# A change to a kernel

A Trainium2 kernel in Tile. Each change is traced through the code before it is run; then its result is given, and at the end why.

## The inputs

From the reference program:

~~~python
D_MODEL = 1024
BATCH = 1
SEQ = 1024
DEPTH = 1
M_HEADS = 4
M_QK = 128
M_V = 256
M_CHUNK = 128
A_HEADS = 8
A_DH = 64
A_DV = 2 * A_DH
Q_BLOCK = 128
ROPE_THETA = 10000.0
D_FF = 2816
CONV_W = 3
EPS = 1e-6
M_QK_W = M_HEADS * M_QK
M_V_W = M_HEADS * M_V
N_GATE = 4 * M_HEADS
A_QK_W = A_HEADS * 2 * A_DH
A_V_W = A_HEADS * A_DV
SPLITS = (M_QK_W, M_QK_W, M_V_W, M_V_W, N_GATE, A_QK_W, A_QK_W, A_V_W, D_MODEL, D_MODEL)
D_IN = sum(SPLITS)
kernel_name = "hybrid_mlstm_diffattn_convffn_encoder"
_first_inputs = setup_inputs
_narrow_inputs = setup_inputs
~~~

The reference program's inputs, by name, type and shape:

~~~text
x: float32 [1, 1024, 1024]
norm1: float32 [1, 1024]
w_in: float32 [1, 1024, 8208]
gate_bias: float32 [1, 16]
m_out_norm: float32 [1, 1024]
q_norm: float32 [1, 64]
k_norm: float32 [1, 64]
lam_q1: float32 [1, 64]
lam_k1: float32 [1, 64]
lam_q2: float32 [1, 64]
lam_k2: float32 [1, 64]
a_out_norm: float32 [1, 128]
p_a: float32 [1, 1024, 1024]
p_b: float32 [1, 1024, 1024]
w_o: float32 [1, 1024, 1024]
norm2: float32 [1, 1024]
w_up: float32 [1, 1024, 5632]
conv_w: float32 [1, 3, 1, 5632]
conv_b: float32 [1, 5632]
w_down: float32 [1, 2816, 1024]
~~~

## The kernel

This version passes the check below. Parts that the changes do not touch are left out, as marked.

~~~python
from contextlib import ExitStack
import numpy as np
import concourse.bass as bass
import concourse.tile as tile
from concourse import mybir
from concourse.masks import make_identity
from concourse._compat import with_exitstack
F32 = mybir.dt.float32
F32R = mybir.dt.float32r
AF = mybir.ActivationFunctionType
ALU = mybir.AluOpType
AX = mybir.AxisListType
PSUM = bass.MemoryType.PSUM
DRAM = bass.MemoryType.DRAM
P = 128
S = 1024
D = 1024
KT = D // P
NB = S // P
MH, MQK, MV = 4, 128, 256
AH, DH, DV = 8, 64, 128
DFF = 2816
NFF = DFF // P
EPS = 1e-6
LAM_INIT = 0.2
O_MQ, O_MK, O_MV, O_MO, O_MG = 0, 512, 1024, 2048, 3072
# ... lines 27 to 33 stand in the diff
    def __init__(self, nc, tc, ctx, I):
        self.nc, self.tc, self.I = nc, tc, I
        self.wp = ctx.enter_context(tc.tile_pool(name="wp", bufs=1))
# ... lines 37 to 43 stand in the diff
    def psum(self, ctx, small, nbig=2):
        self.nbig = nbig
        self.pp = ctx.enter_context(self.tc.tile_pool(name=self.nm("pp"), bufs=1, space=PSUM, reuse_waits="tile"))
        self.sm = small
    def big(self, dt=F32):
        return self.pp.tile([P, 1024], dt, tag="big", bufs=self.nbig, name=self.nm("big"))
    def small(self, dt=F32, tag="sm"):
        return self.pp.tile([P, 512], dt, tag=tag, bufs=self.sm[tag], name=self.nm(tag))
    def split(self, hi, lo, src, lo_eng=None):
        self.nc.scalar.copy(hi, src)
# ... lines 54 to 64 stand in the diff
        gr = []
        for g in range(2):
            loads, off = [], 0
            for s in srcs:
                n = s.shape[-1]
                loads.append((
                    lambda r, o=off, n=n: r.rearrange("p (k c) -> p k c", k=4)[:, :, o:o + n],
                    s[g * 512:(g + 1) * 512].rearrange("(k p) c -> p k c", p=P)))
                off += n
            hi, lo = self.wgran(loads, lo_eng)
            gr.append((hi.rearrange("p (k c) -> p k c", k=4), lo.rearrange("p (k c) -> p k c", k=4)))
        return lambda k: (gr[k // 4][0][:, k % 4], gr[k // 4][1][:, k % 4])
    def mm3(self, ps, a, b, start, stop):
        mm = self.nc.tensor.matmul
        mm(ps, a[0], b[0], start=start, stop=False)
        mm(ps, a[0], b[1], start=False, stop=False)
        mm(ps, a[1], b[0], start=False, stop=stop)
    def proj_cm(self, ps, w, c0, x, half):
        for _ in self.proj_cm_g(ps, w, c0, x, half):
            pass
    def proj_cm_g(self, ps, w, c0, x, half):
        t = slice(half * 512, half * 512 + 512)
        for k in range(KT):
            wh, wl = w(k)
            self.mm3(ps, (wh[:, c0:c0 + P], wl[:, c0:c0 + P]),
                     (x[0][k][:, t], x[1][k][:, t]), k == 0, k == KT - 1)
            if k % 2 == 1:
                yield
    def proj_tm(self, ps, w, x, blk):
        for _ in self.proj_tm_g(ps, w, x, blk):
            pass
# ... lines 96 to 101 left out
    def gate_w(self, gg):
        if gg not in self.gst and gg < 8:
            off = (O_GA, O_GB)[gg // 4] + (gg % 4) * 256
            self.gst[gg] = self.load_w([self.I["w_in"][0][:, off:off + 256]], self.nc.gpsimd)
    def gates(self, count, pool, ahead=False):
        for _ in range(count):
            n = self.ng
            if n >= 32:
                return
            self.ng += 1
            m, half, gidx = (n // 2) % 8, n % 2, n // 16
            self.gate_w(n // 4)
            if ahead and n % 4 == 2:
# ... lines 115 to 149 stand in the diff
    R = 36
    with tc.tile_pool(name="ml", bufs=1, reuse_waits="tile") as mp, ExitStack() as es:
        K.psum(es, {"pj": 2, "cr": 4}, 1)
        def row(tag="rA", bufs=None):
            return mp.tile([R, 1024], F32, tag="r4", bufs=9, name=K.nm("row"))
        def c8(name):
            return mp.tile([R, 8], F32, tag=name, name=name)
# ... lines 157 to 171 stand in the diff
                for j in range(4):
# ... lines 173 to 192 stand in the diff
        V.memset(rb, 0.0)
        for j, (src, dst) in enumerate(((0, 0), (8, 32), (4, 64), (12, 96))):
            A.copy(gwh[:, :, dst:dst + 4], graw[:, :, src:src + 4])
            V.tensor_tensor(gwl[:, :, dst:dst + 4], graw[:, :, src:src + 4],
                            gwh[:, :, dst:dst + 4].bitcast(F32), op=ALU.subtract)
            p0 = dst % 64
            nc.sync.dma_start(rb[p0:p0 + 4, j // 2:j // 2 + 1],
                              gate_bias[src:src + 4].rearrange("(p o) -> p o", o=1))
        gi, gf = row(), row()
        for half in range(2):
            ps = K.small(tag="pj")
            K.proj_cm(ps, lambda k: (gwh[:, k], gwl[:, k]), 0, xn, half)
            t = slice(half * 512, half * 512 + 512)
# ... lines 206 to 218 left out
        A.activation(e, e, AF.Exp, scale=-1.0)
        A.activation(e, e, AF.Ln, bias=1.0)
        V.scalar_tensor_tensor(gf, gf, 0.0, e, op0=ALU.min, op1=ALU.subtract)
# ... lines 222 to 224 left out
        g, me, mn, mpv, ml = c8("g8"), c8("me8"), c8("mn8"), c8("mp8"), c8("ml8")
        for t_ in (g, me, mn, mpv):
# ... lines 227 to 232 left out
        V.tensor_tensor(gi, gi, b, op=ALU.subtract)
# ... lines 234 to 239 left out
        V.tensor_tensor(ml, g, me, op=ALU.add)
# ... lines 241 to 245 left out
        V.tensor_tensor(gm, g, mn, op=ALU.subtract)
        V.tensor_tensor(a1, gm, mpv, op=ALU.add)
# ... lines 248 to 251 left out
        V.tensor_tensor(ch(nu), ch(M), b8(mpv), op=ALU.max)
# ... lines 253 to 259 left out
        V.tensor_tensor(ch(iw), b8(mpv), ch(nu), op=ALU.subtract)
        A.activation(iw, iw, AF.Exp)
        G.dma_start(iw_d, iw)
        V.tensor_tensor(e2, b, nu, op=ALU.add)
        A.activation(e2, e2, AF.Exp, scale=-1.0)
        V.tensor_tensor(ch(e1), ch(c), b8(gm), op=ALU.add)
        A.activation(e1, e1, AF.Exp)
        cols = []
        for nme, r_ in (("cT", c), ("e1T", e1), ("e2T", e2)):
# ... lines 269 to 271 left out
            t_ = mp.tile([P, 8, R], F32, tag=nme, name=nme)
# ... lines 273 to 276 left out
        for d in range(2):
            src = a1_d[32 * d:32 * d + 4, :].rearrange("r c -> (r c)").rearrange("(o n) -> o n", o=1)
# ... lines 279 to 288 left out
        def core(h, qT, kT, kt, va):
# ... lines 290 to 296 left out
                pm = mp.tile([P, 1024], F32, tag="r4", bufs=9, name=K.nm("pm"))
# ... lines 298 to 305 left out
                qs = mp.tile([P, 1024], F32, tag="r4", bufs=9, name=K.nm("qs"))
                G.dma_start(qs, bc(iw_d[rr:rr + 1, :], [P, 1024]))
                G.tensor_tensor(qs, qT, qs, op=ALU.mult)
                kw = mp.tile([P, 8, P], F32, tag="r4", bufs=9, name=K.nm("kw"))
# ... lines 310 to 341 left out
            ss = mp.tile([P, 16], F32, tag="mss", bufs=2, name=K.nm("mss"))
            junk = mp.tile([P, MV], F32, tag="mjunk", bufs=1, name=K.nm("mjunk"))
# ... lines 344 to 361 left out
        for h in range(MH):
            hs = core(h, *cur)
            t1 = ogate(h)
            if h + 1 < MH:
                cur = project(h + 1)
# ... lines 367 to 370 left out
def attention(K, xn, hb_d):
    nc, tc, I = K.nc, K.tc, K.I
    w_in = I["w_in"][0]
    V, G, A, T = nc.vector, nc.gpsimd, nc.scalar, nc.tensor
    with tc.tile_pool(name="at", bufs=1, reuse_waits="tile") as ap, ExitStack() as es:
        K.psum(es, {"pj": 1, "po": 1, "pt": 2})
        aon = ap.tile([P, 1], F32, tag="aon", name="aon")
        nc.sync.dma_start(aon, I["a_out_norm"][0].rearrange("(p o) -> p o", o=1))
        V.tensor_scalar(aon, aon, 1.0 - LAM_INIT, None, op0=ALU.mult)
        lq = ap.tile([P, 4, DH], F32, tag="gq", name="lq")
        for j, nme in enumerate(("lam_q1", "lam_k1", "lam_q2", "lam_k2")):
            nc.sync.dma_start(lq[:, j, :], bc(I[nme], [P, DH]))
        lam = ap.tile([P, 4], F32, tag="lam", name="lam")
        for j in range(2):
            V.tensor_tensor(lq[:, 2 * j, :], lq[:, 2 * j, :], lq[:, 2 * j + 1, :], op=ALU.mult)
            V.tensor_reduce(lam[:, j:j + 1], lq[:, 2 * j, :], op=ALU.add, axis=AX.X)
        A.activation(lam[:, 0:2], lam[:, 0:2], AF.Exp)
# ... lines 388 to 396 stand in the diff
            nc.sync.dma_start(gq[:, 1, c_, :], bc(I["k_norm"], [P, DH]))
        V.tensor_scalar(gq[:, 0], gq[:, 0], DH ** -0.5, None, op0=ALU.mult)
        class Obj:
            pass
        pend = []
        QD, TD = 3, 2
        def later(n, f):
            pend.append([n, f])
# ... lines 405 to 410 left out
        def flush():
            while pend:
                tick()
        def load_v(hp):
            o = Obj()
            o.w = K.load_w([w_in[:, O_AV + hp * 256:O_AV + hp * 256 + 256]], G)
            o.v = [(ap.tile([P, 8, DV], F32R, tag="vh", bufs=3, name=K.nm("vh")),
                    ap.tile([P, 8, DV], F32R, tag="vl", bufs=3, name=K.nm("vl"))) for _ in range(2)]
            return o
        def v_piece(o, bp, tag="pj"):
# ... lines 421 to 427 stand in the diff
        def load_qk(h):
            o = Obj()
            o.w = K.load_w([w_in[:, O_AQ + h * 128:O_AQ + h * 128 + 128], w_in[:, O_AK + h * 128:O_AK + h * 128 + 128]], G)
            o.q, o.k, o.st = [], [], {}
            return o
        def qk_piece(o, bp, tag="pj"):
            ps = K.small(tag=tag)
            for j in range(2):
                yield from K.proj_tm_g(ps[:, j * 256:(j + 1) * 256], o.w, xn, bp * 2 + j)
            raw = ap.tile([P, 512], F32, tag="raw", bufs=2, name=K.nm("raw"))
            A.copy(raw, ps)
            sq = ap.tile([P, 512], F32, tag="sq", bufs=1, name=K.nm("sq"))
            A.activation(sq, raw, AF.Square)
            G.tensor_tensor(raw.rearrange("p (b c) -> p b c", b=2), raw.rearrange("p (b c) -> p b c", b=2),
                            bc(gq.rearrange("p t c d -> p (t c d)").rearrange("p (o c) -> p o c", o=1), [P, 2, 256]),
                            op=ALU.mult)
            ss = ap.tile([P, 24], F32, tag="qss", bufs=2, name=K.nm("qss"))
            V.tensor_reduce(ss[:, 0:8], sq.rearrange("p (c d) -> p c d", d=DH), op=ALU.add, axis=AX.X)
            rstd_pow(K, ss[:, 16:24], ss[:, 0:8], DH, ss[:, 8:16], 8)
            later(QD, lambda: qk_rope(o, bp, raw, sq, ss))
        def qk_rope(o, bp, raw, sq, ss):
            r3 = raw.rearrange("p (c d) -> p c d", d=DH)
            V.tensor_tensor(r3, r3, bc(ss[:, 16:24].rearrange("p (c o) -> p c o", o=1), [P, 8, DH]), op=ALU.mult)
            m1 = ap.tile([P, 512], F32, tag="m1", bufs=1, name=K.nm("m1"))
            m2 = sq
            def v4(t_):
                return t_.rearrange("p (b g f) -> p b g f", b=2, g=8)
            def v5(t_):
# ... lines 456 to 465 stand in the diff
            A.copy(sg[:, :, 0:4:3, :], x5[:, :, 0])
            V.tensor_tensor(sg[:, :, 1:3, :], x5[:, :, 0], sg[:, :, 0:4:3, :].bitcast(F32), op=ALU.subtract)
            for j in range(2):
                A.copy(sg[:, j, 4:8, :].rearrange("p (c o) d -> p c o d", o=2),
                       bc(x5[:, j, 1].rearrange("p c (o d) -> p c o d", o=1), [P, 2, 2, DH]))
            V.tensor_tensor(sg[:, :, 8:10, :], x5[:, :, 1], sg[:, :, 4:8:2, :].bitcast(F32), op=ALU.subtract)
            o.st[bp] = st
        def qk_turn(o, bp):
            if bp not in o.st:
                flush()
            st = o.st[bp]
            q_ = ap.tile([P, 2, 256], F32R, tag="qst", bufs=5, name=K.nm("qst"))
            if bp % 2 == 0:
                o.k.append(ap.tile([P, 3, 512], F32R, tag="kst", bufs=3, name=K.nm("kst")))
            ko = slice((bp % 2) * 256, (bp % 2) * 256 + 256)
            for s0, dst in ((0, q_[:, :, :]), (2, o.k[-1][:, 0:2, ko]), (4, o.k[-1][:, 2:3, ko])):
                n = 2 if s0 < 4 else 1
                pt = K.small(F32R, tag="pt")
                for s_ in range(n):
                    for j in range(2):
                        T.transpose(pt[:, s_ * 256 + j * P:s_ * 256 + (j + 1) * P], st[:, j, s0 + s_, :], K.identr)
                A.copy(dst, pt[:, :n * 256].rearrange("p (s t) -> p s t", s=n))
            o.q.append(q_)
        def soft(o, st, j):
            t = slice(j * P, (j + 1) * P)
            if j == 0:
                st.inv = ap.tile([P, 8], F32, tag="inv", bufs=3, name=K.nm("inv"))
            sm = ap.tile([P, 8], F32, tag="smx", bufs=3, name=K.nm("smx"))
            pt = []
            for c_ in range(2):
                sp = K.big()
                hr = slice(c_ * DH, c_ * DH + DH)
                for half in range(2):
                    out = sp[:, half * 512:half * 512 + 512]
                    T.matmul(out, o.q[st.qp][:, c_, t], o.k[half][:, c_, :], start=True, stop=False)
                    T.matmul(out, o.q[st.qp][hr, c_, t], o.k[half][hr, 2, :], start=False, stop=True)
                V.tensor_reduce(sm[:, c_:c_ + 1], sp, op=ALU.max, axis=AX.X, negate=True)
                p_ = ap.tile([P, 1024], F32, tag=f"p{c_}", bufs=3 - 2 * c_, name=K.nm("p"))
                A.activation(p_, sp, AF.Exp, bias=sm[:, c_:c_ + 1], accum_out=sm[:, 2 + c_:3 + c_])
                pt.append(p_)
            V.reciprocal(sm[:, 4:6], sm[:, 2:4])
            V.tensor_copy(st.inv[:, j:j + 1], sm[:, 4:5])
            V.scalar_tensor_tensor(sm[:, 6:7], sm[:, 5:6], lam[:, 2:3], sm[:, 2:3], op0=ALU.mult, op1=ALU.mult)
            V.scalar_tensor_tensor(pt[0], pt[1], sm[:, 6:7], pt[0], op0=ALU.mult, op1=ALU.add)
            st.w.append(pt[0])
# ... lines 511 to 515 left out
        def av(st, hook):
            vh, vl = st.v
            n = (st.h * 4 + st.qp) % 2
            po = po_t[:, n * 256:n * 256 + 256]
            wT = []
            def turn(kp):
# ... lines 522 to 528 left out
                K.split(wh, wl, pt)
                wT.append((wh, wl))
            turn(0)
            turn(1)
            for kp in range(4):
                yield
                if kp < 2:
                    turn(kp + 2)
                if kp == 1 and hook:
                    hook()
                wh, wl = wT[kp]
                for kk in range(2):
# ... lines 541 to 575 stand in the diff
        def both(g1, g2):
            live = [g1, g2]
            while live:
                for g in list(live):
                    if next(g, live) is live:
                        live.remove(g)
                    elif g is g2:
                        tick()
# ... lines 584 to 608 stand in the diff
            run(qk_piece(o, bp, alt[bp % 2]))
            if bp:
                qk_turn(o, bp - 1)
        vo = load_v(0)
        run(v_piece(vo, 0, "pj"))
        qk_turn(o, 3)
        steps = [step(i // 4, i % 4) for i in range(AH * 4)]
        soft(o, steps[0], 0)
# ... lines 617 to 695 stand in the diff
                            V.tensor_tensor(tg[:, t], tg[:, t], ya[m][:, t], op=ALU.add)
                            K.split(y[0][m][:, t], y[1][m][:, t], tg[:, t])
        xv = I["x"][0]
        acc = []
        for blk in range(NB):
# ... lines 701 to 708 stand in the diff
                    for j in range(2):
                        K.proj_tm(ps[:, j * 256:(j + 1) * 256], w, y, half * 4 + bp * 2 + j)
# ... lines 711 to 720 stand in the diff
    V, G, A, T = nc.vector, nc.gpsimd, nc.scalar, nc.tensor
    w_up, w_dn = I["w_up"][0], I["w_down"][0]
    cw = fp.tile([P, 3, 44], F32, tag="cw", name="cw")
    cb = fp.tile([P, 44], F32, tag="cb", name="cb")
    for t in range(3):
        nc.sync.dma_start(cw[:, t, :], I["conv_w"][0][t, 0].rearrange("(k p) -> p k", p=P))
    nc.sync.dma_start(cb, I["conv_b"][0].rearrange("(k p) -> p k", p=P))
    def conv(j, w, c0):
        u = K.big()
        for half in range(2):
            K.proj_cm(u[:, half * 512:half * 512 + 512], w, c0, xn, half)
        c = g4("cv")
        A.activation(c, u, AF.Identity, bias=cb[:, j:j + 1], scale=cw[:, 1, j:j + 1])
# ... lines 734 to 741 left out
        V.tensor_tensor(a, a, g, op=ALU.mult)
# ... lines 743 to 746 left out
    def down(j0, hs):
        ws = [K.wgran([(lambda r: r, w_dn[(j0 + i) * P:(j0 + i + 1) * P, :])]) for i in range(2)]
        last = j0 + 2 == NFF
        for blk in range(NB):
# ... lines 751 to 767 left out
def encoder_block(ctx, tc, I, out):
    nc = tc.nc
    K = Kern(nc, tc, ctx, I)
    K.ident = K.cp.tile([P, P], F32, tag="ident", name="ident")
    make_identity(nc, K.ident)
    K.identr = K.cp.tile([P, P], F32R, tag="identr", name="identr")
    nc.scalar.copy(K.identr, K.ident)
    K.ones = K.cp.tile([P, P], F32, tag="ones", name="ones")
    nc.vector.memset(K.ones, 1.0)
    K.mhalf = K.cp.tile([P, 8], F32, tag="mhalf", name="mhalf")
    nc.vector.memset(K.mhalf, -0.5)
    g1 = K.cp.tile([P, KT], F32, tag="g1", name="g1")
    nc.sync.dma_start(g1, I["norm1"][0].rearrange("(k p) -> p k", p=P))
# ... lines 781 to 799 stand in the diff
        attention(K, xn, hb_d)
# ... lines 801 to 807 stand in the diff
    pos = np.arange(S, dtype=np.float32)
# ... lines 809 to 815 stand in the diff
    nc = _bacc.Bacc("TRN2", target_bir_lowering=False, num_devices=1)
    arrays, I = {}, {}
    data = {n: np.ascontiguousarray(inputs[n]) for n in _INS}
    data["rope_cos"], data["rope_sin"] = rope_const()
    for name, a in data.items():
        arrays[f"in_{name}_dram"] = a
        I[name] = nc.dram_tensor(f"in_{name}_dram", a.shape, mybir.dt.from_np(a.dtype), kind="ExternalInput").ap()
    out = nc.dram_tensor("out_dram", (1, S, D), F32, kind="ExternalOutput").ap()
    with tile.TileContext(nc, schedule_with_timeline_sim=True) as tc:
        encoder_block(tc, I, out[0])
    r = _run(nc, [arrays], core_ids=[0])
    return r.results[0]["out_dram"]
~~~

## The check

Each version is built for the chip and then run in the instruction-level simulator with its race detector on. The run must end, and the outputs must be finite and agree with the reference within bounds. A version can fail by a data race, a semaphore race, a deadlock, NaN or inf, wrong values, a read of memory that it has not written, or a refusal by the build. The simulator fills memory that was never written with NaN and refuses most reads of bytes that still belong to an earlier tile. Tile gives a tile its slot at its first write; tiles of one tag take their slots in the order in which the code first writes them, while other ready work may be reordered; a deadlock over slots is found when the kernel is built.

## Change 1, to the kernel above

~~~diff
--- before.py
+++ after.py
@@ -27,7 +27,18 @@
 O_AQ, O_AK, O_AV, O_GA, O_GB = 3088, 4112, 5136, 6160, 7184
 NEG = -1.0e30
 MG = 4
-LAST = (1, 1, 2, 1, 1, 1, 1, 2, 1, 1)
+NW = 4
+NR = 1
+NCG = 3
+HAG = ()
+HAN = 4
+PA = (0, 0, 0, 0, 0, 0, 0, 1)
+PAW = 2
+NH = 4
+PRO = 4
+LAST = (2, 2, 2, 2, 0, 0, 0, 0)
+TURN0 = {1: (0,), 2: (2,)}
+TURN1 = {1: (1,), 2: (3,)}
 def bc(ap, shape):
     return ap.broadcast_to(shape)
 class Kern:
@@ -37,7 +48,7 @@
         self.cp = ctx.enter_context(tc.tile_pool(name="cp", bufs=1))
         self.dr = ctx.enter_context(tc.tile_pool(name="dr", bufs=1, space=DRAM))
         self.n = 0
-        self.gst, self.ng = {}, 0
+        self.gst, self.ng, self.ny = {}, 0, 0
     def nm(self, s):
         self.n += 1
         return f"{s}_{self.n}"
@@ -54,11 +65,11 @@
         (lo_eng or self.nc.vector).tensor_tensor(lo, src, hi.bitcast(F32), op=ALU.subtract)
     def wgran(self, loads, lo_eng=None):
         nc = self.nc
-        raw = self.wp.tile([P, 1024], F32, tag="wraw", bufs=2, name=self.nm("wraw"))
+        raw = self.wp.tile([P, 1024], F32, tag="wraw", bufs=NR, name=self.nm("wraw"))
         for view, src in loads:
             nc.sync.dma_start(view(raw), src)
-        hi = self.wp.tile([P, 1024], F32R, tag="whi", bufs=3, name=self.nm("whi"))
-        lo = self.wp.tile([P, 1024], F32R, tag="wlo", bufs=3, name=self.nm("wlo"))
+        hi = self.wp.tile([P, 1024], F32R, tag="whi", bufs=NH, name=self.nm("whi"))
+        lo = self.wp.tile([P, 1024], F32R, tag="wlo", bufs=NW, name=self.nm("wlo"))
         self.split(hi, lo, raw, lo_eng)
         return hi, lo
     def load_w(self, srcs, lo_eng=None):
@@ -115,35 +126,54 @@
                 self.gate_w(n // 4 + 1)
             ps = self.small(tag="pj")
             yield from self.proj_cm_g(ps, self.gst[n // 4], (m % 2) * P, self.xn, half)
-            tg = pool.tile([P, 512], F32, tag="tg", bufs=1, name=self.nm("tg"))
+            tg = pool.tile([P, 512], F32, tag="raw", bufs=2, name=self.nm("tg"))
             self.nc.scalar.activation(tg, ps, AF.Tanh, scale=0.5)
             self.nc.sync.dma_start(self.sig_d[gidx][m * P:(m + 1) * P, half * 512:half * 512 + 512], tg)
+    def load_ha(self, rtile):
+        self.ha = ([], [])
+        for k in range(KT):
+            self.ha[0].append(self.xs("hah", F32R))
+            self.ha[1].append(self.xs("hal", F32R))
+            raw = rtile(k)
+            self.nc.sync.dma_start(raw, self.ha_d[k * P:(k + 1) * P, :])
+            self.split(self.ha[0][k], self.ha[1][k], raw, self.nc.gpsimd if k in HAG else None)
+    def early_ya(self, tg, wide):
+        m = self.ny
+        self.ny += 1
+        if m % 2 == 0:
+            self.wpa = self.load_w([self.I["p_a"][0][:, m * P:m * P + 256]])
+        self.nc.sync.dma_start(tg, self.sig_d[0][m * P:(m + 1) * P, :])
+        ps = self.big() if wide else None
+        for half in range(2):
+            t = slice(half * 512, half * 512 + 512)
+            pv = ps[:, t] if wide else self.small(tag="pj")
+            yield from self.proj_cm_g(pv, self.wpa, (m % 2) * P, self.ha, half)
+            self.nc.vector.scalar_tensor_tensor(tg[:, t], tg[:, t], 1.0, pv, op0=ALU.add, op1=ALU.mult)
+        self.nc.sync.dma_start(self.ya_d[m * P:(m + 1) * P, :], tg)
 def rstd_pow(K, out, ss, n, scr, width):
     K.nc.vector.tensor_scalar(scr, ss, 1.0 / n, EPS, op0=ALU.mult, op1=ALU.add)
     K.nc.gpsimd.tensor_tensor(out, scr, K.mhalf[:scr.shape[0], :width], op=ALU.pow)
-def norm_transpose(K, xb, xT, gain, tmp, g4):
+def norm_transpose(K, xb, xT, gain, tmp, half, dst, psf):
     nc = K.nc
-    for half in range(2):
-        xs = []
+    xs = []
+    for b4 in range(4):
+        x = xb(half * 4 + b4)
+        ss = tmp.tile([P, 2], F32, tag="nss", bufs=8, name=K.nm("nss"))
+        junk, o = dst(x)
+        nc.scalar.activation(junk, x, AF.Square, accum_out=ss[:, 0:1])
+        r = tmp.tile([P, 1], F32, tag="nr", bufs=8, name=K.nm("nr"))
+        rstd_pow(K, r, ss[:, 0:1], D, ss[:, 1:2], 1)
+        nc.vector.tensor_scalar(o, x, r, None, op0=ALU.mult)
+        xs.append(o)
+    t = slice(half * 512, half * 512 + 512)
+    for k in range(KT):
+        ps = psf(k)
         for b4 in range(4):
-            blk = half * 4 + b4
-            x = xb(blk)
-            ss = tmp.tile([P, 2], F32, tag="nss", bufs=8, name=K.nm("nss"))
-            o = g4("nxs")
-            nc.scalar.activation(o, x, AF.Square, accum_out=ss[:, 0:1])
-            r = tmp.tile([P, 1], F32, tag="nr", bufs=8, name=K.nm("nr"))
-            rstd_pow(K, r, ss[:, 0:1], D, ss[:, 1:2], 1)
-            nc.vector.tensor_scalar(o, x, r, None, op0=ALU.mult)
-            xs.append(o)
-        for k in range(KT):
-            ps = K.small()
-            for b4 in range(4):
-                nc.tensor.transpose(ps[:, b4 * P:(b4 + 1) * P], xs[b4][:, k * P:(k + 1) * P], K.ident)
-            t = slice(half * 512, half * 512 + 512)
-            nc.scalar.activation(xT[0][k][:, t], ps, AF.Copy, scale=gain[:, k:k + 1])
-            nc.vector.scalar_tensor_tensor(xT[1][k][:, t], ps, gain[:, k:k + 1],
-                                           xT[0][k][:, t].bitcast(F32), op0=ALU.mult, op1=ALU.subtract)
-def mlstm(K, xn, gate_bias, ha_d):
+            nc.tensor.transpose(ps[:, b4 * P:(b4 + 1) * P], xs[b4][:, k * P:(k + 1) * P], K.ident)
+        nc.scalar.activation(xT[0][k][:, t], ps, AF.Copy, scale=gain[:, k:k + 1])
+        nc.vector.scalar_tensor_tensor(xT[1][k][:, t], ps, gain[:, k:k + 1],
+                                       xT[0][k][:, t].bitcast(F32), op0=ALU.mult, op1=ALU.subtract)
+def mlstm(K, xn, g1, gate_bias, ha_d):
     nc, tc, I = K.nc, K.tc, K.I
     w_in = I["w_in"][0]
     V, G, A, T = nc.vector, nc.gpsimd, nc.scalar, nc.tensor
@@ -157,15 +187,45 @@
         mom = K.cp.tile([P, 8], F32, tag="mom", name="mom")
         nc.sync.dma_start(mom, I["m_out_norm"][0].rearrange("(k p) -> p k", p=P))
         V.tensor_scalar(mom, mom, 0.5, None, op0=ALU.mult)
-        def project(h):
+        xv = I["x"][0]
+        def load_x(half):
+            r = []
+            for b4 in range(4):
+                blk = half * 4 + b4
+                t = mp.tile([P, 1024], F32, tag="r4", bufs=9, name=K.nm("x"))
+                nc.sync.dma_start(t, xv[blk * P:(blk + 1) * P, :])
+                r.append(t)
+            return r
+        def norm(xs, half):
+            norm_transpose(K, lambda blk: xs[blk % 4], xn, g1, mp, half,
+                           lambda x: (K.big(), x), lambda k: K.small(tag="cr"))
+        def project(h, first=False):
+            if first:
+                xs0 = load_x(0)
             wqk = K.load_w([w_in[:, O_MQ + h * 128:O_MQ + h * 128 + 128], w_in[:, O_MK + h * 128:O_MK + h * 128 + 128]])
+            if first:
+                xs1 = load_x(1)
             qT = mp.tile([P, 1024], F32, tag="qT", bufs=2, name=K.nm("qT"))
             kT = mp.tile([P, 1024], F32, tag="kT", bufs=1, name=K.nm("kT"))
-            for dst, c0, sc in ((qT, 0, 1.0), (kT, 128, MQK ** -0.5)):
-                for half in range(2):
+            va = mp.tile([P, 8, MV + 1], F32, tag="va", bufs=2, name=K.nm("va"))
+            G.memset(va[:, :, MV:MV + 1], 1.0)
+            wv = None
+            if first:
+                norm(xs0, 0)
+            for half in range(2):
+                for dst, c0, sc in ((qT, 0, 1.0), (kT, 128, MQK ** -0.5)):
                     ps = K.small(tag="pj")
                     K.proj_cm(ps, wqk, c0, xn, half)
                     A.activation(dst[:, half * 512:half * 512 + 512], ps, AF.Copy, scale=sc)
+                if wv is None:
+                    wv = K.load_w([w_in[:, O_MV + h * MV:O_MV + (h + 1) * MV]])
+                for bp in range(half * 2, half * 2 + 2):
+                    ps = K.small(tag="pj")
+                    for j in range(2):
+                        K.proj_tm(ps[:, j * MV:(j + 1) * MV], wv, xn, bp * 2 + j)
+                    A.copy(va[:, bp * 2:bp * 2 + 2, 0:MV], ps.rearrange("p (j v) -> p j v", j=2))
+                if first and half == 0:
+                    norm(xs1, 1)
             kt = mp.tile([P, 8, P], F32, tag="kt", bufs=2, name=K.nm("kt"))
             for half in range(2):
                 ps = K.small(tag="cr")
@@ -173,20 +233,12 @@
                     c_ = half * 4 + j
                     T.transpose(ps[:, j * P:(j + 1) * P], kT[:, c_ * P:(c_ + 1) * P], K.ident)
                 A.copy(kt[:, half * 4:half * 4 + 4, :].rearrange("p c d -> p (c d)"), ps)
-            wv = K.load_w([w_in[:, O_MV + h * MV:O_MV + (h + 1) * MV]])
-            va = mp.tile([P, 8, MV + 1], F32, tag="va", bufs=2, name=K.nm("va"))
-            G.memset(va[:, :, MV:MV + 1], 1.0)
-            for bp in range(4):
-                ps = K.small(tag="pj")
-                for j in range(2):
-                    K.proj_tm(ps[:, j * MV:(j + 1) * MV], wv, xn, bp * 2 + j)
-                A.copy(va[:, bp * 2:bp * 2 + 2, 0:MV], ps.rearrange("p (j v) -> p j v", j=2))
             return qT, kT, kt, va
-        cur = project(0)
+        cur = project(0, True)
         graw = mp.tile([P, 8, 16], F32, tag="graw", name="graw")
         nc.sync.dma_start(graw, w_in[:, O_MG:O_MG + 16].rearrange("(k p) c -> p k c", p=P))
-        gwh = K.wp.tile([P, 8, P], F32R, tag="whi", bufs=3, name="gwh")
-        gwl = K.wp.tile([P, 8, P], F32R, tag="wlo", bufs=3, name="gwl")
+        gwh = K.wp.tile([P, 8, P], F32R, tag="whi", bufs=NH, name="gwh")
+        gwl = K.wp.tile([P, 8, P], F32R, tag="wlo", bufs=NW, name="gwl")
         G.memset(gwh.bitcast(F32), 0.0)
         G.memset(gwl.bitcast(F32), 0.0)
         rb = mp.tile([R, 2], F32, tag="rb", name="rb")
@@ -388,9 +440,9 @@
         V.tensor_tensor(lam[:, 2:3], lam[:, 1:2], lam[:, 0:1], op=ALU.subtract)
         V.tensor_scalar(lam[:, 2:3], lam[:, 2:3], -LAM_INIT, None, op0=ALU.add)
         cos = ap.tile([P, 8, 32], F32, tag="cos", name="cos")
-        sin = ap.tile([P, 8, 2, 32], F32, tag="sin", name="sin")
+        sin = ap.tile([P, 8, 32], F32, tag="sin", name="sin")
         nc.sync.dma_start(cos, I["rope_cos"].rearrange("(b p) f -> p b f", p=P))
-        nc.sync.dma_start(sin, I["rope_sin"].rearrange("(b p) (h f) -> p b h f", p=P, h=2))
+        nc.sync.dma_start(sin, I["rope_sin"].rearrange("(b p) f -> p b f", p=P))
         gq = ap.tile([P, 2, 2, DH], F32, tag="gq", name="gq")
         for c_ in range(2):
             nc.sync.dma_start(gq[:, 0, c_, :], bc(I["q_norm"], [P, DH]))
@@ -421,7 +473,9 @@
             ps = K.small(tag=tag)
             for j in range(2):
                 yield from K.proj_tm_g(ps[:, j * 256:(j + 1) * 256], o.w, xn, bp * 2 + j)
-            p3 = ps.rearrange("p (j v) -> p j v", j=2)
+            raw = ap.tile([P, 512], F32, tag="raw", bufs=2, name=K.nm("raw"))
+            A.copy(raw, ps)
+            p3 = raw.rearrange("p (j v) -> p j v", j=2)
             for hh in range(2):
                 t = slice(bp * 2, bp * 2 + 2)
                 K.split(o.v[hh][0][:, t, :], o.v[hh][1][:, t, :], p3[:, :, hh * DV:(hh + 1) * DV])
@@ -456,10 +510,11 @@
                 return t_.rearrange("p (b g h f) -> p b g h f", b=2, g=4, h=2)
             cb_ = cos[:, bp * 2:bp * 2 + 2].rearrange("p b (o f) -> p b o f", o=1)
             V.tensor_tensor(v4(m1), v4(raw), bc(cb_, [P, 2, 8, 32]), op=ALU.mult)
-            for j in range(2):
-                sb_ = sin[:, bp * 2 + j:bp * 2 + j + 1]
-                G.tensor_tensor(v5(m2)[:, j], v5(raw)[:, j, :, ::-1, :], bc(sb_, [P, 4, 2, 32]), op=ALU.mult)
-            V.tensor_tensor(m1, m1, m2, op=ALU.add)
+            sb_ = bc(sin[:, bp * 2:bp * 2 + 2].rearrange("p b (o f) -> p b o f", o=1), [P, 2, 4, 32])
+            for h_ in range(2):
+                G.tensor_tensor(v5(m2)[:, :, :, h_], v5(raw)[:, :, :, 1 - h_], sb_, op=ALU.mult)
+                V.tensor_tensor(v5(m1)[:, :, :, h_], v5(m1)[:, :, :, h_], v5(m2)[:, :, :, h_],
+                                op=ALU.add if h_ else ALU.subtract)
             st = ap.tile([P, 2, 5, P], F32R, tag="st", bufs=2, name=K.nm("st"))
             x5 = m1.rearrange("p (b t c d) -> p b t c d", b=2, t=2, c=2)
             sg = st.rearrange("p b s (o d) -> p b (s o) d", d=DH)
@@ -541,35 +596,29 @@
                     kb = kp * 2 + kk
                     o = slice(kk * 256, kk * 256 + 256)
                     K.mm3(po, (vh[:, kb, :], vl[:, kb, :]), (wh[:, o], wl[:, o]), kb == 0, kb == 7)
-            st.og = ap.tile([P, 256], F32, tag="og", bufs=2, name=K.nm("og"))
-            st.osq = ap.tile([P, 256], F32, tag="osq", bufs=1, name=K.nm("osq"))
-            A.activation(st.og, po, AF.Copy, scale=aon)
-            A.activation(st.osq, po, AF.Square)
+            st.og = ap.tile([P, 256], F32, tag="og", bufs=3, name=K.nm("og"))
+            A.copy(st.og, po)
             st.po = po
         def tail1(st):
             po, inv = st.po, st.inv
             for j in range(2):
-                T.matmul(po[:, j:j + 1], st.osq[:, j * P:(j + 1) * P], K.ones[:, 0:1], start=True, stop=True)
-            V.tensor_tensor(inv[:, 2:4], inv[:, 0:2], inv[:, 0:2], op=ALU.mult)
-            V.tensor_tensor(inv[:, 4:6], po[:, 0:2], inv[:, 2:4], op=ALU.mult)
+                T.transpose(po[:, j * P:(j + 1) * P], st.og[:, j * P:(j + 1) * P], K.ident)
+            for j in range(2):
+                A.activation(st.og[:, j * P:(j + 1) * P], po[:, j * P:(j + 1) * P], AF.Square, accum_out=inv[:, 2 + j:3 + j])
+            for j in range(2):
+                V.scalar_tensor_tensor(inv[:, 4 + j:5 + j], inv[:, 2 + j:3 + j], inv[:, j:j + 1], inv[:, j:j + 1], op0=ALU.mult, op1=ALU.mult)
             rstd_pow(K, inv[:, 2:4], inv[:, 4:6], DV, inv[:, 6:8], 2)
-            later(TD, lambda: tail1b(st))
-        def tail1b(st):
-            inv = st.inv
-            V.tensor_tensor(inv[:, 2:4], inv[:, 2:4], inv[:, 0:2], op=ALU.mult)
-            st.dg = []
+        def tail2(st):
+            po, inv = st.po, st.inv
             for j in range(2):
-                dg = ap.tile([P, P], F32, tag="dg", bufs=2, name=K.nm("dg"))
-                V.tensor_scalar(dg, K.ident, inv[:, 2 + j:3 + j], None, op0=ALU.mult)
-                st.dg.append(dg)
-        def tail2(st):
-            if not hasattr(st, "dg"):
-                flush()
-            po = st.po
+                t = slice(j * P, (j + 1) * P)
+                V.tensor_scalar(st.og[:, t], po[:, t], inv[:, 2 + j:3 + j], inv[:, j:j + 1], op0=ALU.mult, op1=ALU.mult)
             for j in range(2):
-                T.matmul(po[:, j * P:(j + 1) * P], K.ones, st.dg[j], start=True, stop=True)
-            V.tensor_tensor(st.og, st.og, po, op=ALU.mult)
-            nc.sync.dma_start(hb_d[st.h * DV:(st.h + 1) * DV, st.qp * 256:st.qp * 256 + 256], st.og)
+                t = slice(j * P, (j + 1) * P)
+                T.transpose(po[:, t], st.og[:, t], K.ident)
+            oT = ap.tile([P, 256], F32, tag="oT", bufs=1, name=K.nm("oT"))
+            A.activation(oT, po, AF.Copy, scale=aon)
+            nc.sync.dma_start(hb_d[st.h * DV:(st.h + 1) * DV, st.qp * 256:st.qp * 256 + 256], oT)
         def run(g):
             for _ in g:
                 tick()
@@ -584,25 +633,35 @@
         on = vn = None
         def is_v(h):
             return h % 2 == 1 and h + 1 < AH
+        def vtile():
+            tag = ("vh", "vl")[K.ny % 2]
+            t = ap.tile([P, 8, DV], F32R, tag=tag, bufs=3, name=K.nm("ya"))
+            return t.bitcast(F32).rearrange("p k c -> p (k c)")
+        def rtile(k):
+            t = ap.tile([P, 8, DV], F32, tag=("vh", "vl")[k % 2], bufs=3, name=K.nm("hraw"))
+            return t.rearrange("p k c -> p (k c)")
         def filler(h, n):
             nonlocal on, vn
-            if n == 1 and h + 1 < AH:
-                on = load_qk(h + 1)
-            if n == 5 and h + 1 < AH:
-                if is_v(h + 1):
-                    vn = load_v((h + 2) // 2)
+            last = h + 1 == AH
+            if n == 2 and not last:
+                if is_v(h):
+                    vn = load_v((h + 1) // 2)
                 else:
                     K.gate_w(K.ng // 4)
-            if 2 <= n < 6 and h + 1 < AH:
-                yield from qk_piece(on, n - 2)
-                return
-            hv, m = (h, n + 2) if n < 6 else (h + 1, n - 6)
-            if is_v(hv):
-                yield from v_piece(vn, m)
-            elif hv < AH - 1:
+            if n == 6 and h + 2 < AH:
+                on = load_qk(h + 2)
+            if last:
+                yield from K.gates(LAST[n], ap, True)
+                if n == HAN:
+                    K.load_ha(rtile)
+                for _ in range(PA[n]):
+                    yield from K.early_ya(vtile(), False)
+            elif n < 4:
+                yield from qk_piece(on, n)
+            elif is_v(h):
+                yield from v_piece(vn, n - 4)
+            else:
                 yield from K.gates(1, ap)
-            else:
-                yield from K.gates(LAST[m], ap, True)
         o = load_qk(0)
         alt = ("pj", "po")
         for bp in range(4):
@@ -617,79 +676,81 @@
         for bp in range(1, 4):
             run(v_piece(vo, bp, alt[bp % 2]))
         po_t = K.small(tag="po")
-        run(K.gates(2, ap))
+        run(K.gates(PRO, ap))
         soft(o, steps[0], 1)
+        on = load_qk(1)
         for i in range(AH * 4):
             h, qp = i // 4, i % 4
             cur = steps[i]
             nxt = steps[i + 1] if i + 1 < len(steps) else None
             cur.v = vo.v[h % 2]
-            if qp < 3:
-                soft(o, nxt, 0)
-                if i:
-                    tail2(steps[i - 1])
-                both(av(cur, lambda: soft(o, nxt, 1)), filler(h, 2 * qp))
-                if qp == 2 and on is not None:
-                    qk_turn(on, 0)
-                tail1(cur)
-                run(filler(h, 2 * qp + 1))
-                if qp == 2 and on is not None:
-                    qk_turn(on, 1)
-            else:
-                tail2(steps[i - 1])
-                both(av(cur, None), filler(h, 6))
-                if on is not None:
-                    qk_turn(on, 2)
-                    qk_turn(on, 3)
-                    soft(on, nxt, 0)
-                tail1(cur)
-                run(filler(h, 7))
-                if on is not None:
-                    soft(on, nxt, 1)
             if qp == 3:
                 o, on = on, None
-                if h % 2 == 1:
-                    vo = vn
+            if nxt:
+                soft(o, nxt, 0)
+            if i:
+                tail2(steps[i - 1])
+            both(av(cur, (lambda: soft(o, nxt, 1)) if nxt else None), filler(h, 2 * qp))
+            nq = on if qp < 3 else None
+            if nq and qp in TURN0:
+                for t_ in TURN0[qp]:
+                    qk_turn(nq, t_)
+            tail1(cur)
+            run(filler(h, 2 * qp + 1))
+            if nq and qp in TURN1:
+                for t_ in TURN1[qp]:
+                    qk_turn(nq, t_)
+            if qp == 3 and h % 2 == 1:
+                vo = vn
+        for _ in range(PAW):
+            run(K.early_ya(vtile(), True))
         tail2(steps[-1])
-        run(K.gates(32, ap, True))
-def merge_ffn(K, ha_d, hb_d, sig_d, out):
+def merge_ffn(K, ha_d, hb_d, out):
     nc, tc, I = K.nc, K.tc, K.I
     V, G, A, T = nc.vector, nc.gpsimd, nc.scalar, nc.tensor
     with tc.tile_pool(name="mf", bufs=1, reuse_waits="tile") as fp, ExitStack() as es:
         K.psum(es, {"sm": 4})
-        bufs = {"wk": 3, "A": 16, "B": 16, "acc": 8}
+        bufs = {"wk": 2, "B": 16, "acc": 8}
         def g4(name, dt=F32, tag="A"):
+            if tag == "A":
+                return K.xs(name, dt)
             return fp.tile([P, 1024], dt, tag=tag, bufs=bufs[tag], name=K.nm(name))
         def h2(name, tag):
             return [g4(name + "h", F32R, tag) for _ in range(KT)], [g4(name + "l", F32R, tag) for _ in range(KT)]
-        def load_h(src, name, tag):
-            h = ([], [])
-            for k in range(KT):
-                raw = g4("hraw", tag="acc" if tag == "A" else "wk")
-                (nc.sync if tag == "A" else G).dma_start(raw, src[k * P:(k + 1) * P, :])
-                h[0].append(g4(name + "h", F32R, tag))
-                h[1].append(g4(name + "l", F32R, tag))
-                K.split(h[0][k], h[1][k], raw)
-            return h
-        ya = [None] * KT
+        ya = [g4("ya", tag="acc") for _ in range(KT)]
+        for m in range(K.ny):
+            nc.sync.dma_start(ya[m], K.ya_d[m * P:(m + 1) * P, :])
+        hb = ([], [])
+        def load_hb():
+            k = len(hb[0])
+            raw = g4("hraw", tag="wk")
+            G.dma_start(raw, hb_d[k * P:(k + 1) * P, :])
+            hb[0].append(g4("hbh", F32R, "B"))
+            hb[1].append(g4("hbl", F32R, "B"))
+            K.split(hb[0][k], hb[1][k], raw)
         y = None
-        for gidx, (src, pname) in enumerate(((ha_d, "p_a"), (hb_d, "p_b"))):
-            hx = load_h(src, pname, "AB"[gidx])
+        for gidx, (hx, pname) in enumerate(((K.ha, "p_a"), (hb, "p_b"))):
             if gidx == 1:
+                while len(hb[0]) < KT:
+                    load_hb()
                 y = h2("y", "A")
             for cg in range(4):
+                if gidx == 0 and K.ny >= 2 * cg + 2:
+                    continue
                 w = K.load_w([I[pname][0][:, cg * 256:cg * 256 + 256]])
                 for cb in range(2):
                     m = cg * 2 + cb
+                    if gidx == 0 and m < K.ny:
+                        continue
                     tg = g4("tgl", tag="wk")
-                    G.dma_start(tg, sig_d[gidx][m * P:(m + 1) * P, :])
-                    if gidx == 0:
-                        ya[m] = g4("ya", tag="acc")
+                    G.dma_start(tg, K.sig_d[gidx][m * P:(m + 1) * P, :])
                     for half in range(2):
                         t = slice(half * 512, half * 512 + 512)
                         ps = K.small()
                         K.proj_cm(ps, w, cb * P, hx, half)
                         if gidx == 0:
+                            if len(hb[0]) < KT:
+                                load_hb()
                             V.scalar_tensor_tensor(ya[m][:, t], tg[:, t], 1.0, ps, op0=ALU.add, op1=ALU.mult)
                         else:
                             V.scalar_tensor_tensor(tg[:, t], tg[:, t], 1.0, ps, op0=ALU.add, op1=ALU.mult)
@@ -701,8 +762,19 @@
             a_ = g4("x1", tag="acc")
             nc.sync.dma_start(a_, xv[blk * P:(blk + 1) * P, :])
             acc.append(a_)
+        g2 = fp.tile([P, KT], F32, tag="g2", name="g2")
+        nc.sync.dma_start(g2, I["norm2"][0].rearrange("(k p) -> p k", p=P))
+        xn, pw = None, []
+        def pair(k):
+            if k % 2 == 0:
+                pw.append(K.big())
+            return pw[-1][:, k % 2 * 512:k % 2 * 512 + 512]
         for half in range(2):
             for cg in range(4):
+                if half == 1 and cg == NCG:
+                    sp = [g4("nxs", tag="wk") for _ in range(2)] + [g4("nxs", tag="B") for _ in range(2)]
+                    xn = h2("xn2", "B")
+                    norm_transpose(K, lambda blk: acc[blk], xn, g2, fp, 0, lambda x: [sp.pop(0)] * 2, pair)
                 w = K.load_w([I["w_o"][0][:, cg * 256:cg * 256 + 256]])
                 for bp in range(2):
                     ps = K.small()
@@ -711,10 +783,7 @@
                     for j in range(2):
                         a_ = acc[half * 4 + bp * 2 + j][:, cg * 256:cg * 256 + 256]
                         V.scalar_tensor_tensor(a_, ps[:, j * 256:(j + 1) * 256], 0.5, a_, op0=ALU.mult, op1=ALU.add)
-        g2 = fp.tile([P, KT], F32, tag="g2", name="g2")
-        nc.sync.dma_start(g2, I["norm2"][0].rearrange("(k p) -> p k", p=P))
-        xn = h2("xn2", "B")
-        norm_transpose(K, lambda blk: acc[blk], xn, g2, fp, g4)
+        norm_transpose(K, lambda blk: acc[blk], xn, g2, fp, 1, lambda x: [g4("nxs")] * 2, lambda k: K.small())
         ffn(K, fp, g4, acc, xn, out)
 def ffn(K, fp, g4, acc, xn, out):
     nc, tc, I = K.nc, K.tc, K.I
@@ -781,19 +850,14 @@
     ha_d = K.dr.tile([D, S], F32, tag="ha_d", name="ha_d")
     hb_d = K.dr.tile([D, S], F32, tag="hb_d", name="hb_d")
     sig_d = [K.dr.tile([D, S], F32, tag=f"sig{i}", name=f"sig{i}") for i in range(2)]
+    ya_d = K.dr.tile([D, S], F32, tag="ya_d", name="ya_d")
     xv = I["x"][0]
     stop = I.get("_stop")
     with tc.tile_pool(name="xp", bufs=1, reuse_waits="tile") as xp:
-        K.sig_d = sig_d
-        K.xn = xn = [[xp.tile([P, 1024], F32R, tag=f"xn{i}_{k}", name=f"xn{i}_{k}") for k in range(KT)] for i in range(2)]
-        with tc.tile_pool(name="p0", bufs=1, reuse_waits="tile") as p0, ExitStack() as es:
-            K.psum(es, {"sm": 4})
-            def load_x(blk):
-                t = p0.tile([P, 1024], F32, tag="x", bufs=8, name=K.nm("x"))
-                nc.sync.dma_start(t, xv[blk * P:(blk + 1) * P, :])
-                return t
-            norm_transpose(K, load_x, xn, g1, p0, lambda n: p0.tile([P, 1024], F32, tag="nxs", bufs=8, name=K.nm(n)))
-        mlstm(K, xn, I["gate_bias"][0], ha_d)
+        K.sig_d, K.ha_d, K.ya_d = sig_d, ha_d, ya_d
+        K.xs = lambda name, dt=F32: xp.tile([P, 1024], dt, tag="X", bufs=16, name=K.nm(name))
+        K.xn = xn = [[K.xs("xn", F32R) for k in range(KT)] for i in range(2)]
+        mlstm(K, xn, g1, I["gate_bias"][0], ha_d)
         if stop == "mlstm":
             nc.sync.dma_start(out, ha_d)
             return
@@ -801,7 +865,7 @@
         if stop == "attn":
             nc.sync.dma_start(out, hb_d)
             return
-    merge_ffn(K, ha_d, hb_d, sig_d, out)
+        merge_ffn(K, ha_d, hb_d, out)
 _INS = ["x", "norm1", "w_in", "gate_bias", "m_out_norm", "q_norm", "k_norm", "lam_q1", "lam_k1", "lam_q2",
         "lam_k2", "a_out_norm", "p_a", "p_b", "w_o", "norm2", "w_up", "conv_w", "conv_b", "w_down"]
 def rope_const():
@@ -809,7 +873,7 @@
     inv = np.float32(10000.0) ** (-np.arange(0, DH, 2, dtype=np.float32) / np.float32(DH))
     ang = pos[:, None] * inv[None, :].astype(np.float32)
     cos, sin = np.cos(ang).astype(np.float32), np.sin(ang).astype(np.float32)
-    return cos, np.ascontiguousarray(np.concatenate([-sin, sin], axis=1))
+    return cos, sin
 def kernel(**inputs):
     import concourse.bacc as _bacc
     from concourse.bass_utils import run_bass_kernel_spmd as _run
~~~

### Trace

1. Hunks in order.
 - Constants: `NW=4`, `NR=1`, `NH=4`, `PRO=4`, new `LAST`, turn tables.
 - `wgran`: wraw 2→1, whi/wlo 3→4.
 - `gates`: tile tag "tg" becomes "raw", bufs 2. New `load_ha`, `early_ya`.
 - `norm_transpose`: one half per call, with `dst` and `psf`.
 - `mlstm`: loads x into "r4", norms inside `project(0, True)`, interleaves wqk and wv.
 - Attention: sin halved to [P,8,32], v pieces go through "raw", RoPE add/subtract, tails rewritten with transposes, new filler and step loop, trailing `gates(32)` removed.
 - `merge_ffn`: tag "A" becomes pool `xp` tag "X" (16), wk 3→2, `ya` partly from `ya_d`, hb loaded inside the p_a loop, first norm half moved before cg 3 of half 1.
 - Encoder: `ya_d`, `K.xs`, merge moved inside `xp`.

2. First norm. `load_x(0)` and `load_x(1)` take 4+4 of the 9 "r4" slots. `dst` gives `(K.big(), x)`: ScalarE writes an fp32 square to PSUM, which the Trainium skill's PSUM page allows, and nobody reads it. VectorE then scales x in place. Does half 0 of the projections read xn columns not yet written? `proj_cm(..., half)` reads 0:512, and `bp` 0,1 gives blocks 0..3, also 0:512; `norm(xs1, 1)` precedes the second half. `kt` transposes follow both halves. Banks: big 2, pj 2, cr 4 = 8. Closed.

3. Weight slots. wqk (2) and wv (2) are live together: 4 of 4. In attention, `on=load_qk(1)` holds 2, `gate_w` or `load_v` at n=2 takes 2, and qk pieces end at n=3. At n=6 `load_qk(h+2)` takes the slots of the finished qk weights. `wraw` with one slot is split before the next granule loads. No hold-and-wait cycle.

4. Gate count, because the trailing `gates(32)` is gone. New: PRO 4, heads 0,2,4,6 at n=4..7 give 16, `LAST` gives 8: 28. Is `sig_d[1]` left short by four pieces, rows 768..1023? Old count: 2 before the loop; hv=0 gives 2; hv=2,4,6 give 12; `LAST` over m=0..7 gives 10 (1,1,2,1,1,1,1,2), then hv=8 gives 1+1: 28 again, before `gates(32)`. So the passing code either finished four in that last call, or four pieces were already issued elsewhere. `gates` takes a `pool` argument though every printed call passes `ap`, `sig_d` is set before `mlstm`, and `mlstm` has the "pj" tag that `gates` needs; its loop tail after `if h + 1 < MH` is left out. That supports four in `mlstm`, but the deciding lines are left out, so this stays the main risk. With four there, `K.ng` is 4, 8, ..., 24 at the head starts, always a multiple of 4, and ends at 32 at n=3 of head 7.

5. `load_ha` at head 7, n=4. The 16 "X" slots hold xn. Does anything read xn later? qk and v pieces are done, and `LAST` is 0 from n=4. hah/hal are first written in order by `split` after the xn readers finish. `ha_d` was written in `mlstm`. `rtile` rotates vh/vl: three slots each, one held by head 7, the others free. Closed, given step 4's four pieces.

6. `early_ya`. Calls: one at n=7, two after the loop, so ny=3. m=0 loads `wpa`, m=1 reuses it, m=2 loads anew. `tg` is filled from `sig_d[0]` row m, written by gates 0..15. Merge reads `ya_d` for m 0..2; cg 0 skips (3>=2), cg 1 loads and skips m=2, computes m=3. Every `ya` tile has a writer.

7. Turns. Pieces 0,1 at qp 0 and 2,3 at qp 1; turns 0,1 at qp 1, 2,3 at qp 2. "st" has 2 slots: rope(2) is queued at the end of piece 2 and runs three ticks into piece 3, after turn 0; rope(3) runs in filler 4, after turn 1. kst: old 2 plus new k[0] = 3; k[1] comes in turn 2 after the hook's `soft` for qp 3. qst: q[3] plus up to 4, within 5. "raw": at most one pending rope plus one new tile. At qp 3, `o, on = on, None` precedes `soft(o, nxt, 0)`, so the next head's q/k are used, and filler n=6 then sets `on`. `vo = vn` follows the v pieces. vh: one live plus two new = 3.

8. RoPE. Old table [-sin, sin] with swapped halves gave x0·cos − x1·sin and x1·cos + x0·sin. New h_=0 subtracts raw[1]·sin, h_=1 adds raw[0]·sin; broadcast [P,2,4,32] matches. `rope_const` returns plain sin of width 32. Same values.

9. Tails. `og` [dv, token] is transposed to tokens on partitions; Square with `accum_out` sums over dv; multiplied by inv² it equals the old input to rstd. `tail2` scales by rstd·inv, transposes back, applies `aon` per dv. Same formula. `tail2` puts both VectorE reads before its transposes. Could those transposes, which wait for VectorE, land inside `av(i)`'s group in the other half of bank `po_t`? A clear there would make a partial sum be overwritten. Both halves belong to one tile; same-bank access from two engines is serialised, and TensorE pairs keep their queue order within the tensor, so the transposes stay before `kb == 0`. Closed.

10. Merge. wk=2: `tg` holds one slot, each `hraw` the other and is released by its split. Pieces m 3..7 give 10 halves, enough for 8 `load_hb`. The early norm runs when acc[0..3] is final. `sp` takes 2 wk and 2 B; xn2 takes 14 B slots, and h7,l7 wait for `sp`, released by the k=7 transposes, which precede them. `pair` uses 512-column halves of big tiles, one bank each. The last norm takes "X" slots once y's readers are done.

11. Space. Merge: X 65536, B 65536, acc 32768, wk 8192, wp 4096+16384+16384: 208896 bytes, equal to the old 12+64+64+32+32 KiB. cp about 1632 and fp about 1280 reach 211808 of about 212,800, with the rest of `ffn` unchanged. Attention: wp +4, sin −1, tg −2, og +1, osq −1, oT +1, dg −1 = +1 KiB. Printed tiles give about 193 KiB; the `wh`/`wl` bufs are left out. Three each would make 205 KiB, 209920 bytes, plus about 2.3 KB, near 212200. The `mlstm` total cannot be formed; its growth is about 4 KiB plus up to 2 KiB of "raw" and small norm tiles.

12. Weighing. No printed line shows a certain fault. The riskiest read is `sig_d[1]` rows 768..1023 (step 4), whose remaining writer would sit in left-out lines; if absent, merge would read unwritten DRAM. The old schedule's 28 and the new 28 agree, and the unused `pool` generality points to four pieces in `mlstm`. Next is tight SBUF space. The riskiest fully printed access is the `tail2` transpose into `po_t`, closed by the same-tensor bank order. A pass is the likelier result.

Verdict before the run: it passes the check (chance of passing: 75 in 100).

### Result

The version passed the check.

## Why change 1 passed

A near version deadlocked:

~~~text
DeadlockException: Deadlock detected!
Tile va_310_1936 (needed by I-1937, InstMemset from kernel.py::211) is waiting for a slot of tag 'va' of pool 'ml' (bufs=2); all of that tag's slots are held by va_198_1195, va_34_141.
Tile whi_61_287 (needed by I-289, InstTensorCopy from kernel.py::64) is waiting for a slot of tag 'whi' of pool 'wp' (bufs=3); all of that tag's slots are held by whi_23_120, whi_26_127, whi_58_281.
Tile wraw_182_1068 (needed by I-1069, InstDMACopy from kernel.py::70) is waiting for a slot of tag 'wraw' of pool 'wp' (bufs=2); all of that tag's slots are held by wraw_179_1062, wraw_60_285.
[cut]
~~~

From that version to this one (the hunks that bear on the fault; 11 others are left out):

~~~diff
--- before.py
+++ after.py
@@ -28,6 +28,6 @@
 NEG = -1.0e30
 MG = 4
-NW = 3
-NR = 2
+NW = 4
+NR = 1
 NCG = 3
 HAG = ()
@@ -35,5 +35,5 @@
 PA = (0, 0, 0, 0, 0, 0, 0, 1)
 PAW = 2
-NH = 3
+NH = 4
 PRO = 4
 LAST = (2, 2, 2, 2, 0, 0, 0, 0)
~~~

The risky place is `project`. It now calls `wv = K.load_w(...)` after only half 0 of the q and k projections, so both wqk granules are still needed for half 1. The v pieces of half 0 read all eight k, hence both wv granules. That makes four `whi` and four `wlo` tiles live at once, and `NH = 4` and `NW = 4` give exactly four slots.

The near version had `NH = 3`, `NW = 3` and the same `project`. Its message shows `whi_61_287` waiting on `whi_23_120`, `whi_26_127` and `whi_58_281`. These are likely wv's second granule, wqk's two granules and wv's first.

The circle likely closes through "pj", which has two slots. The v tiles for `bp` 0 and 1 are first written before any half 1 q or k tile. They can hold both slots while waiting for wv's second granule, and the last readers of wqk stand behind them.

`wraw_60_285`, likely that granule's raw tile, stays held because its split cannot run. The `wraw` and `va` waits therefore look like consequences. `NR = 1` suffices because each raw tile is released by its own split. The rule that a slot is taken at first write comes from the checker's stated behaviour. That it is returned only after the last access is how Tile releases a tile. The message confirms the exhaustion.

On a chip. No chip run of this version is shown, and a pass in the simulator leaves that open.

The trace in hindsight. Step 3 decided it: "wqk (2) and wv (2) are live together: 4 of 4" is the count that three slots failed. It did not trace the "pj" order that turns a shortage into a deadlock.

One detail in step 4 is false: "`K.ng` is 4, 8, ..., 24 at the head starts". With the assumed four gates in `mlstm` plus `PRO = 4`, head 0 starts at 8; the starts are 8, 12, 12, 16, 16, 20, 20, 24. They remain multiples of 4.

The total of 28 printed gates recounts correctly in both versions. The four in `mlstm` were inferred from left-out lines; the pass settles that `sig_d[1]` is written in full. The attention space estimate in step 11 assumed buffer counts for `wh`/`wl`; the pass settles only that it fits.

To carry over. When a weight load is moved between the two halves of another projection, count the granules live together against the tag's slots, then check whether the last readers of the older weights queue behind tiles that wait for the new ones.
